# A change to a kernel

A Trainium2 kernel in raw Bass. Each change is traced through the code before it is run; then its result is given, and at the end why.

## The inputs

From the reference program:

~~~python
D_MODEL = 1024
BATCH = 1
SEQ = 1024
DEPTH = 2
DEC_BATCH = 8
DEC_SEQ = 1
PAST_LEN = 256
PAGE_SIZE = 128
N_LAYERS_A = DEPTH // 2
N_LAYERS_B = DEPTH - N_LAYERS_A
HEADS_A = 8
DK_A = 128
DV_A = 128
KEY_W_A = HEADS_A * DK_A
VAL_W_A = HEADS_A * DV_A
QKV_W_A = 2 * KEY_W_A + VAL_W_A
PROJ_W_A = QKV_W_A + VAL_W_A + 2 * HEADS_A
CONV_W = 4
GDN_CHUNK = 64
BRANCH_WINDOWS = (128, 512, 2048)
BRANCH_DILATIONS = (1, 4, 16)
N_BRANCH = 3
HEADS_B = 8
KV_HEADS_B = 2
GQA_B = HEADS_B // KV_HEADS_B
HEAD_DIM_B = 64
Q_W_B = N_BRANCH * HEADS_B * HEAD_DIM_B
KV_W_B = N_BRANCH * 2 * KV_HEADS_B * HEAD_DIM_B
OUT_W_B = HEADS_B * HEAD_DIM_B
Q_BLOCK = 128
D_FF = 4 * D_MODEL
EPS = 1e-6
kernel_name = 'yoco_gdn_dilated_alibi_decoder_step'
_drawn_inputs = setup_inputs
def setup_inputs(seed: int = 0) -> dict:
    key = jax.random.key(seed)
    ks = jax.random.split(key, 24)
    f32 = jnp.float32
    nrm = lambda k, shape, s: jax.random.normal(k, shape, f32) * s
    gain = lambda k, shape: 1.0 + 0.02 * jax.random.normal(k, shape, f32)
    dt = jnp.exp(jax.random.uniform(ks[5], (N_LAYERS_A, HEADS_A), f32, np.log(1e-3), np.log(1e-1)))
    return {
        'x_prompt': nrm(ks[0], (BATCH, SEQ, D_MODEL), 1.0),
        'x_sample': nrm(ks[1], (DEC_BATCH, DEC_SEQ, D_MODEL), 1.0),
        'state_a_rec': nrm(ks[2], (N_LAYERS_A, DEC_BATCH, HEADS_A, DK_A, DV_A), 0.1),
        'state_a_conv': nrm(ks[3], (N_LAYERS_A, DEC_BATCH, CONV_W - 1, QKV_W_A), 1.0),
        'cache_b0_kv': nrm(ks[4], (DEC_BATCH, min(BRANCH_WINDOWS[0], PAST_LEN), 2, KV_HEADS_B, HEAD_DIM_B), 1.0),
        'cache_b1_kv': nrm(ks[6], (DEC_BATCH, min(BRANCH_WINDOWS[1], PAST_LEN), 2, KV_HEADS_B, HEAD_DIM_B), 1.0),
        'cache_b2_kv': nrm(ks[7], (DEC_BATCH, min(BRANCH_WINDOWS[2], PAST_LEN), 2, KV_HEADS_B, HEAD_DIM_B), 1.0),
        'norm_mix': gain(ks[8], (DEPTH, D_MODEL)),
        'norm_mlp': gain(ks[9], (DEPTH, D_MODEL)),
        'w_in_a': nrm(ks[10], (N_LAYERS_A, D_MODEL, PROJ_W_A), D_MODEL ** -0.5),
        'conv_a': nrm(ks[11], (N_LAYERS_A, CONV_W, QKV_W_A), CONV_W ** -0.5),
        'a_log': jnp.log(jax.random.uniform(ks[12], (N_LAYERS_A, HEADS_A), f32, 1.0, 16.0)),
        'dt_bias': dt + jnp.log(-jnp.expm1(-dt)),
        'norm_o_a': gain(ks[13], (N_LAYERS_A, DV_A)),
        'w_out_a': nrm(ks[14], (N_LAYERS_A, VAL_W_A, D_MODEL), VAL_W_A ** -0.5),
        'norm_kv': gain(ks[15], (D_MODEL,)),
        'w_kv': nrm(ks[16], (D_MODEL, KV_W_B), D_MODEL ** -0.5),
        'w_q_b': nrm(ks[17], (N_LAYERS_B, D_MODEL, Q_W_B), D_MODEL ** -0.5),
        'w_o_b': nrm(ks[18], (N_LAYERS_B, OUT_W_B, D_MODEL), OUT_W_B ** -0.5),
        'w_up': nrm(ks[19], (DEPTH, D_MODEL, D_FF), D_MODEL ** -0.5),
        'w_down': nrm(ks[20], (DEPTH, D_FF, D_MODEL), D_FF ** -0.5),
        'norm_final': gain(ks[21], (D_MODEL,)),
    }
def setup_inputs(seed=0):
    import zlib
    import numpy as np
    out = dict(_drawn_inputs(seed))
    spreads = {}
    factors = {'norm_o_a': 4.694, 'norm_kv': 22.384, 'norm_final': 20.314, 'norm_mlp': 3.748}
    for name, (base, spread) in spreads.items():
        noise = np.random.default_rng([zlib.crc32(name.encode()), seed]).standard_normal(out[name].shape)
        drawn = base * np.exp(spread * noise) if base else spread * noise
        out[name] = __import__('jax').numpy.asarray(drawn.astype(out[name].dtype))
    for name, factor in factors.items():
        out[name] = (out[name] * factor).astype(out[name].dtype)
    return out
~~~

## The kernel

This version passes the check below. Parts that the changes do not touch are left out, as marked.

~~~python
from collections import namedtuple
from contextlib import ExitStack, contextmanager
import numpy as np
import concourse.bass as bass
from concourse import mybir
F32 = mybir.dt.float32
F32R = mybir.dt.float32r
BF16 = mybir.dt.bfloat16
ALU = mybir.AluOpType
ACT = mybir.ActivationFunctionType
AXX = mybir.AxisListType.X
P = 128
D_MODEL = 1024
SEQ = 1024
# ... lines 15 to 18 left out
KT = D_MODEL // P
CH = SEQ // P
HALF = 512
NT = SEQ + NS
CUTS = (0, 352, 704, NT)
THIRDS = [slice(CUTS[n], CUTS[n + 1]) for n in range(3)]
HD = 64
# ... lines 26 to 34 left out
UW = 4
# ... lines 36 to 66 left out
def tile_of(i):
    b, tile = 2 - i // 8, i % 8
    return b, tile, i % 2, 1 if b == 2 or (b == 1 and tile % 2 == 0) or tile == 0 else 2
# ... lines 70 to 78 left out
    def __init__(self, eng, sem, room=()):
        self.eng, self.sem = eng, sem
# ... lines 81 to 84 left out
    def value(self, name):
        n = self.n.get(name, self.first(name))
        assert n > 0, name
        return n if self.turn is None else n + self.turn * self.per.get(name, 0)
    def skip(self, name, n=1):
        self.n[name] = self.n.get(name, self.first(name)) + n
    def next(self, name, n=1):
        self.skip(name, n)
        return self.value(name)
    def add(self, name, n=1):
        self.skip(name, n)
        self.last = name
        return n
# ... lines 98 to 113 left out
def build(nc, t):
    ctx = ExitStack()
    made = {}
    def sem(name):
        if name not in made:
            made[name] = ctx.enter_context(nc.semaphore(name))
        return made[name]
    offset = [1152]
    def at(name, shape, dt, where=None, word=4):
        size = int(np.prod(shape[1:])) * word
        if where is None:
            place = offset[0]
            offset[0] += -(-size // 32) * 32
        else:
            place = where[0]
            where[0] += -(-size // 32) * 32
            assert where[0] <= where[1], (name, where)
        return nc.alloc_sbuf_tensor_at(name, list(shape), dt, offset=place)
# ... lines 132 to 147 left out
    region = offset[0]
    END = 229368
# ... lines 150 to 205 left out
    assert a[0] <= region + 4 * 3 * (NT + 4)
    slot_2 = 1152 + 2 * UW * HALF * 4
    first_sq = [at(f"first_sq{n}", [P, UW, SEQ], F32, [slot_2 + n * RING * UW * HALF * 4, END]) for n in range(2)]
    s_state = [at(f"s_state{n}", [P, HEADS // 2, NS, P], F32, [slot_2 + n * RING * UW * HALF * 4, END]) for n in range(2)]
    half = UW * NT * 4
    o_in = at("o_in", [P, UW, NT], F32, [x_start + KT * NT * 4, region])
    x_half = [at(f"x_half{n}", [P, UW, NT], F32, [x_start + n * KT * NT * 4 + half, region]) for n in range(2)]
    a = area()
    a[0] += KT * NT * 4
    u_hi = at("u_hi", [P, UW, NT], F32R, a)
    u_lo = at("u_lo", [P, UW, NT], F32R, a)
    relu = at("relu", [P, 352], F32, a)
    a = [region + 2 * KT * NT * 4 + 1408, END]
# ... lines 219 to 224 left out
    prob_t = at("prob_t", [P, 2, 8, P], F32, a)
    bias = at("bias", [P, 8, 2 * P], F32, a)
    o_out = at("o_out", [P, 2, OW], F32, a)
# ... lines 228 to 234 stand in the diff
    s_q = at("s_q", [P, 4 * BRANCH, NS], F32, a)
    dist = at("dist", [P, 3, P], F32, a)
    slopes = at("slopes", [P, BRANCH, 8], F32, a)
    stats = at("stats", [P, 3, 2, 8], F32, a)
    merge_stats = at("merge_stats", [P, 2, 2, 2, 8], F32, a)
    share = at("share", [P, 4, BRANCH, 8], F32, a)
    total = at("total", [P, 5, 8], F32, a)
    prob = at("prob", [P, 2, 8, 2 * P], F32, [(END - 4 * 2 * 8 * 2 * P) // 32 * 32, END])
    assert a[0] <= (END - 4 * 2 * 8 * 2 * P) // 32 * 32
    q_wide = at("q_wide", [P, 4, SEQ], F32, [(END - 4 * 2 * 8 * 2 * P) // 32 * 32, END])
    a = [region + KT * NT * 4 + 4 * 2 * SEQ, END]
    merge = at("merge", [P, 2, 2, 8 * HD], F32, a)
    a = [region + KT * NT * 4 + 4 * (2 * 2 * SEQ + SEQ), END]
    merged = at("merged", [P, 2, 8 * HD], F32, a)
    out_t = [v_feat[:, n, 0:4 * P] for n in (1, 0)]
    part = at("part", [P, 2, 8 * HD], F32, area(region + 4 * CH * P))
    a = [x_start, region]
    x_b = at("x_b", [P, KT, NT], F32, a)
    u_hi_b = at("u_hi_b", [P, UW, NT], F32R, a)
    u_lo_b = at("u_lo_b", [P, UW, NT], F32R, a)
    a = area()
    x_hi_b = at("x_hi_b", [P, KT, NT], F32R, a)
    x_lo_b = at("x_lo_b", [P, KT, NT], F32R, a)
    layers = (Layer(x, x_hi, x_lo, u_hi, u_lo), Layer(x_b, x_hi_b, x_lo_b, u_hi_b, u_lo_b))
    a = [x_start, x_start + KT * NT * 4]
# ... lines 260 to 268 left out
    psum = ctx.enter_context(nc.psum_tensor("psum", [P, 8, HALF], F32))
# ... lines 270 to 272 left out
    halves = [slice(0, HALF), slice(HALF, SEQ)]
# ... lines 274 to 288 left out
    def hc(h):
        return slice(4 * h, 4 * h + 4)
# ... lines 291 to 316 left out
    def _(sp):
        L = Lane(sp, sem, room=["raw_free", "q_tile_free", "merge_free"])
# ... lines 319 to 343 left out
        def save_x(third):
            sp.wait_ge(sem("x_ready"), L.next("x_ready", KT))
            sp.dma_start(t["x_mid"][:, :, THIRDS[third]], x[:, :, THIRDS[third]]
            ).then_inc(sem("x_saved"), L.add("x_saved", 16))
# ... lines 348 to 354 stand in the diff
            third, tile = divmod(n, 4)
            d = DIL[b]
            sp.wait_ge(sem("product_free"), L.next("product_free"))
# ... lines 358 to 360 left out
        def load_query(i):
            b, tile, par, _ = tile_of(i)
# ... lines 363 to 366 left out
            sp.dma_start(q_tile[:, par], t["q"][:, 4 * b:4 * b + 4, tile * P:(tile + 1) * P]
            ).then_inc(sem(f"part{par}_landed"), L.add(f"part{par}_landed", 16))
        def load_merge(c):
            rows = slice(c * P, (c + 1) * P)
            sp.wait_ge(sem("merge_free"), L.next("merge_free"))
            sp.dma_start(merge[:, c % 2], t["att"][rows, :, 0:8 * HD]
            ).then_inc(sem(f"merge{c % 2}_landed"), L.add(f"merge{c % 2}_landed", 16))
            sp.dma_start(merge_stats[:, c % 2].rearrange("p b m s -> p b (m s)"), t["att"][rows, :, 8 * HD:]
            ).then_inc(sem(f"merge{c % 2}_landed"), L.add(f"merge{c % 2}_landed", 16))
        def attention_traffic():
            for part in range(2):
                weight(U_KVQ + 2, part)
            L.skip("x_ready", 4 * KT)
            for third in range(3):
# ... lines 381 to 387 stand in the diff
            for b in (2, 1):
                store_keys(b)
            for part in range(2):
# ... lines 391 to 445 left out
        for part in range(2):
# ... lines 447 to 466 left out
        for part in range(2):
# ... lines 468 to 483 left out
    def _(act):
        L = Lane(act, sem, room=["square_free"])
        lay = layers[0]
        def split_hi(unit, slot, parts=(0, 1)):
            for part in parts:
                act.wait_ge(sem(f"raw{part}_landed"), L.next(f"raw{part}_landed", 16))
                for k in range(2):
                    done = act.activation(w_hi[:, slot, 2 * part + k], w_raw[:, part, k], ACT.Copy,
                                          scale=gains[:, unit * UW + 2 * part + k:unit * UW + 2 * part + k + 1])
                done.then_inc(sem("weight_half_hi"), L.add("weight_half_hi"))
        def skip(*banks):
            for b in banks:
                L.skip(f"bank{b}_full"), L.skip(f"bank{b}_free")
# ... lines 497 to 504 left out
        def norm_root(third):
# ... lines 506 to 508 left out
            ).then_inc(sem("bank3_free"), L.add("bank3_free"))
# ... lines 510 to 550 left out
        for third, b in enumerate((6, 7, 5)):
            act.wait_ge(sem(f"bank{b}_full"), L.next(f"bank{b}_full"))
            act.activation(ab_feat[:, THIRDS[third]], psum[0:4 * HEADS, b, 0:width(third)], ACT.Copy
            ).then_inc(sem(f"bank{b}_free"), L.add(f"bank{b}_free"))
# ... lines 555 to 560 left out
        act.sem_inc(sem("bank4_free"), L.add("bank4_free"))
# ... lines 562 to 580 left out
        def tap0(head, n, cols):
            act.activation(conv_out(head, n)[:, cols], pre[:, n, cols], ACT.Copy,
                           scale=cw[:, head * 12 + n * 4:head * 12 + n * 4 + 1]
# ... lines 584 to 597 left out
        def front(head):
            last = head == HEADS - 1
            blk = blk_of(head)
            def keys(h):
                for c in range(4 * h, 4 * h + 4):
                    done = act.activation(k_tok[:, c], psum[:, 3 + h, (c % 4) * P:(c % 4 + 1) * P], ACT.Copy,
                                          scale=gt[:, 4, head * CH + c:head * CH + c + 1])
                done.then_inc(sem(f"bank{3 + h}_free"), L.add(f"bank{3 + h}_free"))
            for h in range(2):
                act.wait_ge(sem(f"bank{3 + h}_full"), L.next(f"bank{3 + h}_full"))
# ... lines 608 to 622 left out
            for h in range(2):
                L.skip(f"bank{6 + h}_full")
                act.wait_ge(sem(f"bank{6 + h}_free"), L.next(f"bank{6 + h}_free"))
# ... lines 626 to 637 left out
            for h, b in enumerate((4, 6)):
                act.wait_ge(sem(f"bank{b}_full"), L.next(f"bank{b}_full"))
                act.activation(v_conv[:, halves[h]], psum[:, b], ACT.Square
                ).then_inc(sem(f"bank{b}_free"), L.add(f"bank{b}_free"))
            act.wait_ge(sem("bank6_free"), L.value("bank6_free"))
            act.sem_inc(sem("q_squares_ready"), L.add("q_squares_ready"))
            act.wait_ge(sem("product_free"), L.next("product_free", 3))
        def samples_norms():
            act.wait_ge(sem("s_sums_full"), L.next("s_sums_full"))
            act.activation(s_u[:, 0:2], psum[:, 2, 0:2 * HEADS * NS].rearrange("p (k n) -> p k n", k=2), ACT.Sqrt,
                           bias=eps[:, 0:1]).then_inc(sem("s_norms_ready"), L.add("s_norms_ready"))
# ... lines 649 to 651 left out
        def levels(head):
            last = head == HEADS - 1
            for level in range(1, LEVELS + 1):
# ... lines 655 to 670 left out
                if level == 5:
                    act.activation(s_z[:, head], z_g[:, SEQ:NT], ACT.Copy).then_inc(sem("act_order"), L.add("act_order"))
# ... lines 673 to 689 left out
        def recurrence(head):
# ... lines 691 to 712 left out
                    act.wait_ge(sem("bank7_free"), L.next("bank7_free"))
# ... lines 714 to 720 left out
            act.wait_ge(sem("bank3_free"), L.value("bank3_free"))
            act.dma_start(t["p_rec"][:, head:head + 1], state[:].unsqueeze(1)
            ).then_inc(sem("state_stored"), L.add("state_stored", 16))
            act.wait_ge(sem("bank7_free"), L.next("bank7_free"))
# ... lines 725 to 788 left out
        def attention_layer():
# ... lines 790 to 798 left out
            def keep_values(b, h, bank):
                act.wait_ge(sem(f"bank{bank}_full"), L.next(f"bank{bank}_full"))
                act.activation(v_keys[:, b % 2, hc(h)], psum[:, bank].rearrange("p (c n) -> p c n", n=P), ACT.Copy
                ).then_inc(sem(f"bank{bank}_free"), L.add(f"bank{bank}_free"))
# ... lines 803 to 807 left out
            def turned(cur, hs):
                if cur[3] == 2:
                    act.wait_ge(sem("bank5_full"), L.next("bank5_full"))
                    act.activation(prob_t[:, 0, hc(hs)], psum[:, 5].rearrange("p (c n) -> p c n", n=P), ACT.Copy
                    ).then_inc(sem("bank5_free"), L.add("bank5_free"))
            def exps(step, nxt, hs):
# ... lines 814 to 820 stand in the diff
                                   bias=at_stats[:, 0, n:n + 1], accum_out=at_stats[:, 1, n:n + 1]
                    ).then_inc(sem("probs_ready"), L.add("probs_ready"))
            def store_outputs(cur):
                b, tile, par, _ = cur
# ... lines 825 to 827 left out
                for g in range(2):
                    rows = slice(g * HD, (g + 1) * HD)
                    if b == 1:
                        dst = t["att"][:, 0].rearrange("(n r) w -> n r w", r=4)[
                            par * P + g * HD:par * P + (g + 1) * HD, tile // 2:tile // 2 + 1]
                    else:
                        dst = t["att"][:, 1].rearrange("(n r) w -> n r w", r=16)[:, 2 * tile + g:2 * tile + g + 1]
                    act.dma_start(dst, o_out[rows, par].unsqueeze(1)
                    ).then_inc(sem(f"out{par}_stored"), L.add(f"out{par}_stored", 16))
# ... lines 837 to 839 left out
                act.wait_ge(sem("bank7_full"), L.next("bank7_full")), L.skip("bank7_full")
                act.activation(out_t[step > 16], psum[:, 7], ACT.Copy).then_inc(sem("bank7_free"), L.add("bank7_free"))
# ... lines 842 to 845 left out
            for step in range(STEPS):
                prev = tile_of(step - 2) if step > 1 else None
                cur = tile_of(step - 1) if 0 < step < 25 else None
                nxt = tile_of(step) if step < 24 else None
# ... lines 850 to 896 left out
    def _(pool):
        L = Lane(pool, sem)
# ... lines 899 to 914 left out
        for c in range(CH):
            par = c % 2
            big, sums = merge_stats[:, par, :, 0], merge_stats[:, par, :, 1]
            own = stats[:, (16 + c) % 3]
            pool.wait_ge(sem(f"merge{par}_landed"), L.next(f"merge{par}_landed", 32))
# ... lines 920 to 922 left out
            ).then_inc(sem("pool_order"), L.add("pool_order"))
            pool.tensor_tensor(share[:, 0, 1:3], o3(total[:, 1], 2), big, ALU.subtract
            ).then_inc(sem("pool_order"), L.add("pool_order"))
            pool.wait_ge(sem("pool_order"), L.value("pool_order"))
            pool.sem_inc(sem("share_args_ready"), L.add("share_args_ready"))
            pool.wait_ge(sem("shares_ready"), L.next("shares_ready"))
            pool.tensor_tensor(share[:, 2, 0], share[:, 1, 0], own[:, 1], ALU.mult
            ).then_inc(sem("pool_order"), L.add("pool_order"))
            pool.tensor_tensor(share[:, 2, 1:3], share[:, 1, 1:3], sums, ALU.mult).then_inc(sem("pool_order"), L.add("pool_order"))
            pool.wait_ge(sem("pool_order"), L.value("pool_order"))
            pool.tensor_tensor(total[:, 2], share[:, 2, 0], share[:, 2, 1], ALU.add).then_inc(sem("pool_order"), L.add("pool_order"))
            pool.wait_ge(sem("pool_order"), L.value("pool_order"))
            pool.tensor_tensor(total[:, 3], total[:, 2], share[:, 2, 2], ALU.add).then_inc(sem("total_ready"), L.add("total_ready"))
            pool.wait_ge(sem("weights_ready"), L.next("weights_ready"))
            pool.tensor_tensor(heads(part[:, 0]), heads(merge[:, par, 0]), by_head(share[:, 3, 1]), ALU.mult
            ).then_inc(sem("pool_order"), L.add("pool_order"))
            pool.tensor_tensor(heads(part[:, 1]), heads(merge[:, par, 1]), by_head(share[:, 3, 2]), ALU.mult
            ).then_inc(sem("merge_free"), L.add("merge_free"))
            pool.wait_ge(sem("pool_order"), L.value("pool_order"))
# ... lines 942 to 944 left out
    def _(dve):
        L = Lane(dve, sem, room=["out0_stored", "out1_stored", "head_output_stored", "state_stored"])
        v = dve
        lay = layers[0]
        for name, n in CREDIT.items():
            v.sem_inc(sem(name), n)
# ... lines 951 to 958 left out
        def skip(*banks):
            for b in banks:
                L.skip(f"bank{b}_full"), L.skip(f"bank{b}_free")
        def x_square(third, k):
            total = sq_sums[:, third % 2, 0:width(third)]
            one, two = (sq_part[:, n, 0:width(third)] for n in range(2))
            v.wait_ge(sem("square_ready"), L.next("square_ready"))
            if k == 1:
                v.tensor_tensor(total, one, two, ALU.add).then_inc(sem("square_free"), L.add("square_free", 2))
# ... lines 968 to 977 left out
        def norm_diagonal(third):
            rows = width(third) // 4
            v.wait_ge(sem("bank3_free"), L.next("bank3_free"))
            L.skip("bank3_full")
            v.reciprocal(rs_col[0:rows, third, 1], rs_col[0:rows, third, 0]).then_inc(sem("dve_order"), L.add("dve_order"))
# ... lines 983 to 986 left out
        def norm_scales(third):
            v.wait_ge(sem("bank4_full"), L.next("bank4_full"))
            v.tensor_copy(rs[:, THIRDS[third]], psum[:, 4, 0:width(third)]
            ).then_inc(sem("bank4_free"), L.add("bank4_free"))
# ... lines 991 to 1026 left out
        v.tensor_tensor(w_ab[:], w_ab[:], b3(g_ab[:], KT, 2 * HEADS), ALU.mult).then_inc(sem("dve_order"), L.add("dve_order"))
        v.wait_ge(sem(L.last), L.value(L.last))
        v.tensor_copy(w_ab_split[:, :, 0], w_ab[:]).then_inc(sem("dve_order"), L.add("dve_order"))
# ... lines 1030 to 1046 left out
        ).then_inc(sem("dve_order"), L.add("dve_order"))
# ... lines 1048 to 1050 left out
        for k in range(1, KT):
# ... lines 1052 to 1054 left out
                v.wait_ge(sem("dve_order"), L.value("dve_order"))
            mark = "sample_squares_ready" if k == KT - 1 else "dve_order"
            v.tensor_tensor(sq[:, 1], one, first_sq[k // UW][:, k % UW], ALU.add).then_inc(sem(mark), L.add(mark))
# ... lines 1058 to 1060 left out
        v.memset(pre[:, :, 0:3], 0.0).then_inc(sem("dve_order"), L.add("dve_order"))
        v.wait_ge(sem("bank4_free"), L.next("bank4_free"))
        L.skip("bank4_full")
        v.reciprocal(rs_tok[:, 1], rs_tok[:, 0]).then_inc(sem("dve_order"), L.add("dve_order"))
        v.wait_ge(sem("dve_order"), L.value("dve_order"))
        v.tensor_tensor(sq[:, 0].rearrange("p (c n) -> p c n", n=P), o3(ident[:], CH), b3(rs_tok[:, 1], CH), ALU.mult
        ).then_inc(sem("rs_wide_ready"), L.add("rs_wide_ready"))
        v.reciprocal(s_rs, s_rs).then_inc(sem("dve_order"), L.add("dve_order"))
        v.wait_ge(sem("dve_order"), L.value("dve_order"))
        skip(6, 7)
        v.wait_ge(sem("bank5_free"), L.next("bank5_free"))
        L.skip("bank5_full")
        v.tensor_tensor(s_ab[:], ab_feat[:, SEQ:], s_rs[0:4 * HEADS], ALU.mult).then_inc(sem("dve_order"), L.add("dve_order"))
        v.wait_ge(sem("dve_order"), L.value("dve_order"))
# ... lines 1075 to 1080 left out
        v.tensor_tensor(three[0], turned[:, 0], o3(rs_tok[:, 1], HEADS), ALU.mult).then_inc(sem("dve_order"), L.add("dve_order"))
        v.tensor_tensor(three[1], turned[:, 1], o3(rs_tok[:, 1], HEADS), ALU.mult
        ).then_inc(sem("bank5_free"), L.add("bank5_free"))
        v.wait_ge(sem("bank5_free"), L.value("bank5_free"))
        v.tensor_tensor(three[1], three[1], b3(dtb[:, 1], HEADS, CH), ALU.add).then_inc(sem("dve_order"), L.add("dve_order"))
        v.wait_ge(sem("bank5_full"), L.next("bank5_full"))
        wide = psum[:, 5, 0:P].rearrange("p (m h n) -> p m h n", m=2, n=NS)
        v.tensor_copy(s_three[0], wide[:, 0]).then_inc(sem("dve_order"), L.add("dve_order"))
        v.tensor_tensor(s_three[1], wide[:, 1], b3(dtb[:, 1], HEADS, NS), ALU.add
        ).then_inc(sem("bank5_free"), L.add("bank5_free"))
        v.wait_ge(sem("dve_order"), L.value("dve_order"))
        v.wait_ge(sem("bank5_free"), L.value("bank5_free"))
        v.scalar_tensor_tensor(ab[:, 2], ab[:, 1], -1.0, ab[:, 1], ALU.mult, ALU.max
        ).then_inc(sem("gate_args_ready"), L.add("gate_args_ready"))
        for h, b in enumerate((4, 7)):
            v.wait_ge(sem(f"bank{b}_full"), L.next(f"bank{b}_full"))
            v.tensor_copy(rs[:, halves[h]], psum[:, b]).then_inc(sem(f"bank{b}_free"), L.add(f"bank{b}_free"))
        v.wait_ge(sem("bank4_free"), L.value("bank4_free"))
        v.wait_ge(sem("bank7_free"), L.value("bank7_free"))
# ... lines 1100 to 1102 left out
        v.tensor_scalar(ab[:, 0], ab[:, 0], 1.0, None, ALU.add).then_inc(sem("dve_order"), L.add("dve_order"))
# ... lines 1104 to 1106 left out
        v.reciprocal(beta, ab[:, 0, 0:64]).then_inc(sem("dve_order"), L.add("dve_order"))
        v.reciprocal(s_gate[:, 0], s_three[0]).then_inc(sem("dve_order"), L.add("dve_order"))
        v.scalar_tensor_tensor(ab[:, 2], ab[:, 4], -1.0, ab[:, 3], ALU.add, ALU.subtract
        ).then_inc(sem("dve_order"), L.add("dve_order"))
        v.wait_ge(sem("softplus_log_ready"), L.next("softplus_log_ready"))
        v.wait_ge(sem(L.last), L.value(L.last))
        v.tensor_tensor(ab[:, 5], ab[:, 5], ab[:, 2], ALU.subtract).then_inc(sem("dve_order"), L.add("dve_order"))
        v.wait_ge(sem(L.last), L.value(L.last))
        v.scalar_tensor_tensor(ab[:, 5], ab[:, 1], 0.0, ab[:, 5], ALU.max, ALU.add
        ).then_inc(sem("dve_order"), L.add("dve_order"))
        v.wait_ge(sem(L.last), L.value(L.last))
        v.scalar_tensor_tensor(s_three[3], s_three[5], -1.0, b3(dtb[:, 0], HEADS, NS), ALU.mult, ALU.mult
        ).then_inc(sem("dve_order"), L.add("dve_order"))
# ... lines 1120 to 1125 left out
        v.tensor_copy(g_sum, psum[:, 4, 0:64]).then_inc(sem("bank4_free"), L.add("bank4_free"))
        v.wait_ge(sem("bank7_full"), L.next("bank7_full"))
        v.tensor_copy(e_last, psum[:, 7, 0:64]).then_inc(sem("bank7_free"), L.add("bank7_free"))
        v.wait_ge(sem("bank4_free"), L.value("bank4_free"))
        v.wait_ge(sem("bank7_free"), L.value("bank7_free"))
# ... lines 1131 to 1133 left out
        v.tensor_scalar(e_neg, e_pos, -1.0, None, ALU.mult).then_inc(sem("dve_order"), L.add("dve_order"))
        v.tensor_scalar(g_sum, g_sum, -1.0, None, ALU.mult).then_inc(sem("dve_order"), L.add("dve_order"))
        v.wait_ge(sem(L.last), L.value(L.last))
        v.tensor_copy(g_keep[:], ab[:, 3, 0:64]).then_inc(sem("dve_order"), L.add("dve_order"))
        v.wait_ge(sem(L.last), L.value(L.last))
        def tap(head, n, j, cols):
            out = conv_out(head, n)[:, cols]
            mark = "taps_ready" if j == 3 else "dve_order"
# ... lines 1142 to 1153 left out
            ).then_inc(sem("dve_order"), L.add("dve_order"))
# ... lines 1155 to 1161 left out
        def samples_squares():
            v.wait_ge(sem("s_silu_ready"), L.next("s_silu_ready"))
            for n in range(2):
                out = s_u[:, 2 + n].rearrange("p (h n) -> p h n", n=NS)
                mark = "s_squares_ready" if n else "dve_order"
# ... lines 1167 to 1169 left out
            v.reciprocal(s_u[:, 0:2], s_u[:, 0:2]).then_inc(sem("dve_order"), L.add("dve_order"))
# ... lines 1171 to 1173 left out
                v.tensor_tensor(out, raw, out, ALU.mult).then_inc(sem("dve_order"), L.add("dve_order"))
            v.wait_ge(sem(L.last), L.value(L.last))
            v.tensor_copy(s_u[:, 6:8].rearrange("p k n -> p (k n)").rearrange("p (b m n) -> p m b n", b=4, m=2),
                          s_u[:, 0:2].rearrange("p m (b n) -> p m b n", b=4)).then_inc(sem("dve_order"), L.add("dve_order"))
# ... lines 1178 to 1183 left out
            ).then_inc(sem("dve_order"), L.add("dve_order"))
            v.wait_ge(sem("dve_order"), L.value("dve_order"))
# ... lines 1186 to 1190 left out
            v.tensor_tensor(s_u[:, 3, cols], psum[:, 2, 16:32], gate(1)[:, cols], ALU.mult).then_inc(sem("dve_order"), L.add("dve_order"))
# ... lines 1192 to 1217 left out
        def samples_update(u):
# ... lines 1219 to 1225 left out
            mark = "s_state_ready" if h else "s_half_ready"
# ... lines 1227 to 1273 left out
        def front(head):
# ... lines 1275 to 1277 left out
            hs = slice(head * CH, (head + 1) * CH)
# ... lines 1279 to 1281 left out
            for h in range(2):
                v.wait_ge(sem("k_squares_ready"), L.next("k_squares_ready"))
                mark = "k_sums_ready" if h else "dve_order"
# ... lines 1285 to 1291 left out
            for h in range(2):
                v.wait_ge(sem(f"bank{6 + h}_full"), L.next(f"bank{6 + h}_full"))
                v.tensor_tensor(dec[:, hc(h)], psum[:, 6 + h].rearrange(four, n=P), o3(msk[:], 4), ALU.min
                ).then_inc(sem(f"bank{6 + h}_free"), L.add(f"bank{6 + h}_free"))
# ... lines 1296 to 1310 left out
            for p, b in enumerate((3, 6, 4, 5)):
                v.wait_ge(sem(f"bank{b}_full"), L.next(f"bank{b}_full"))
                both = psum[:, b].rearrange("p (c m n) -> p m c n", m=2, n=P)
                two = slice(2 * p, 2 * p + 2)
# ... lines 1315 to 1317 left out
                ).then_inc(sem(f"bank{b}_free"), L.add(f"bank{b}_free"))
# ... lines 1319 to 1324 left out
            def values(h, b):
                v.wait_ge(sem(f"bank{b}_full"), L.next(f"bank{b}_full"))
                v.tensor_tensor(v_tok[:, hc(h)], psum[:, b].rearrange(four, n=P), b3(col[:, 2, hc(h)], 4), ALU.mult
                ).then_inc(sem(f"bank{b}_free"), L.add(f"bank{b}_free"))
# ... lines 1329 to 1407 left out
        def recurrence(head):
            last = head == HEADS - 1
            nxt = head + 1
# ... lines 1411 to 1447 left out
            for c in range(CH):
# ... lines 1449 to 1451 left out
                ).then_inc(sem("bank4_free"), L.add("bank4_free"))
# ... lines 1453 to 1455 left out
                ).then_inc(sem("bank5_free"), L.add("bank5_free"))
# ... lines 1457 to 1459 left out
                ).then_inc(sem("bank3_free"), L.add("bank3_free"))
# ... lines 1461 to 1575 left out
        def attention_layer():
# ... lines 1577 to 1580 left out
            def take(b, tiles, tile, third, n, bank, wide=False):
                d = DIL[b]
                w = prompt_width(third)
                def by_class(ap):
                    return ap.rearrange("p (r i) -> p i r", r=d)[:, prompt(third, d)]
                src = psum[:, bank, 0:w].rearrange("p (i r) -> p i r", r=d)
                scale = rs[:, prompt(third)].rearrange("p (i r) -> p i r", r=d)
# ... lines 1588 to 1597 stand in the diff
                    v.scalar_tensor_tensor(by_class(q_wide[:, tile]), src, HD ** -0.5, scale, ALU.mult, ALU.mult
                    ).then_inc(sem(mark), L.add(mark))
                else:
                    if stored[n % 2]:
                        v.wait_ge(sem(f"q{n % 2}_stored"), L.next(f"q{n % 2}_stored", 16))
                    stored[n % 2] = 1
                    v.scalar_tensor_tensor(q_stage[:, n % 2, 0:w].rearrange("p (r i) -> p i r", r=d), src, HD ** -0.5,
                                           scale, ALU.mult, ALU.mult).then_inc(sem(mark), L.add(mark))
# ... lines 1606 to 1611 left out
            def kv_ready():
                v.wait_ge(sem("dve_order"), L.value("dve_order"))
                v.wait_ge(sem("product_free"), L.value("product_free"))
                v.sem_inc(sem("kv_ready"), L.add("kv_ready"))
            for n in range(12):
                stage_begin(n)
                if n in (1, 6):
                    split_lo(U_KVQ + 2 + (n == 6), 2 + (n == 6))
# ... lines 1620 to 1629 stand in the diff
                if n in (1, 6):
                    split_lo(U_KVQ + 4 + (n == 6), (n == 6) * 1)
                third, tile = divmod(n, 4)
                take(2, 4, tile, third, n, TAKES[n % 6], True)
            def bias_of(b):
                v.wait_ge(sem(L.last), L.value(L.last))
                for kt, which in (((0, 0), (1, 1)) if b < 2 else ((1, 2),)):
                    v.tensor_tensor(bias[:, :, kt * P:(kt + 1) * P], o3(dist[:, which], 8), b3(slopes[:, b], 8),
                                         ALU.mult).then_inc(sem("dve_order"), L.add("dve_order"))
# ... lines 1639 to 1658 stand in the diff
                v.wait_ge(sem("bank6_full"), L.next("bank6_full"))
                v.tensor_copy(prob_t[:, 1, hc(hs)], psum[:, 6].rearrange("p (c n) -> p c n", n=P)
                ).then_inc(sem("bank6_free"), L.add("bank6_free"))
            def outputs(step, prev):
                par = prev[2]
                v.wait_ge(sem(f"out{par}_stored"), L.next(f"out{par}_stored", 32))
                v.tensor_copy(o_out[:, par, 8 * HD:], stats[:, (step - 2) % 3].rearrange("p m s -> p (m s)")
# ... lines 1666 to 1668 left out
                v.tensor_copy(o_out[:, par, 0:8 * HD], psum[:, 7]).then_inc(sem("out_taken"), L.add("out_taken"))
            def chunk_maxima(c):
                par = c % 2
                big = merge_stats[:, par, :, 0]
                v.wait_ge(sem(f"merge{par}_landed"), L.next(f"merge{par}_landed", 32))
# ... lines 1674 to 1692 left out
            def merge_low(c):
                toks = slice(c * P, (c + 1) * P)
                v.wait_ge(sem("merge_hi_ready"), L.next("merge_hi_ready"))
                v.tensor_tensor(u_lo_b[:, :, toks], psum[:, 0].rearrange("p (c n) -> p c n", n=P), f(u_hi_b[:, :, toks]),
                                ALU.subtract).then_inc(sem("bank0_free"), L.add("bank0_free"))
# ... lines 1698 to 1723 left out
            def samples_outputs():
# ... lines 1725 to 1731 left out
                v.sem_inc(sem("decode_done"), L.add("decode_done"))
# ... lines 1733 to 1753 left out
            for step in range(STEPS):
                prev = tile_of(step - 2) if step > 1 else None
                cur = tile_of(step - 1) if 0 < step < 25 else None
                nxt = tile_of(step) if step < 24 else None
# ... lines 1758 to 1822 left out
    def _(pe):
        L = Lane(pe, sem, room=["product_free", "out_taken"] + [f"bank{b}_free" for b in range(8)])
# ... lines 1825 to 1850 left out
        def transposes(bank, pairs, began=None):
            pe.wait_ge(sem(f"bank{bank}_free"), L.next(f"bank{bank}_free"))
# ... lines 1853 to 1859 left out
            done.then_inc(sem(f"bank{bank}_full"), L.add(f"bank{bank}_full"))
        def norm_sums(third):
            rows = width(third) // 4
            pe.wait_ge(sem("square_free"), L.next("square_free", KT))
            pe.wait_ge(sem("bank3_free"), L.next("bank3_free"))
# ... lines 1865 to 1868 left out
        def norm_wide(third):
            rows = width(third) // 4
            pe.wait_ge(sem("rs_wide_ready"), L.next("rs_wide_ready"))
            pe.wait_ge(sem("bank4_free"), L.next("bank4_free"))
# ... lines 1873 to 1900 left out
        def dense(head, first, last):
            for m in range(first, last):
# ... lines 1903 to 1909 left out
                if k == 0 and bank > 2:
                    L.skip("product_free")
                    pe.wait_ge(sem(f"bank{bank}_free"), L.next(f"bank{bank}_free"))
# ... lines 1913 to 1919 left out
        for b in (6, 7, 5):
            pe.wait_ge(sem(f"bank{b}_free"), L.next(f"bank{b}_free"))
        pe.wait_ge(sem("w_ab_ready"), L.next("w_ab_ready"))
        for k in range(KT):
# ... lines 1924 to 1928 left out
            for third, b in enumerate((6, 7, 5)):
# ... lines 1930 to 1932 left out
                if k == KT - 1:
                    done.then_inc(sem(f"bank{b}_full"), L.add(f"bank{b}_full"))
# ... lines 1935 to 1938 left out
        pe.wait_ge(sem("bank4_free"), L.next("bank4_free"))
# ... lines 1940 to 1945 left out
        for b in (6, 7):
            pe.wait_ge(sem(f"bank{b}_free"), L.next(f"bank{b}_free"))
            L.skip(f"bank{b}_free", -1)
        pe.wait_ge(sem("bank5_free"), L.next("bank5_free"))
# ... lines 1950 to 2008 left out
        def front(head):
# ... lines 2010 to 2012 left out
            def scores(p, b):
                pe.wait_ge(sem(f"bank{b}_free"), L.next(f"bank{b}_free"))
                for c in (2 * p, 2 * p + 1):
                    lo = (c % 2) * 2 * P
                    mm(psum[:, b, lo:lo + P], chunk(k, c), chunk(k, c), start=True, stop=True)
                    done = mm(psum[:, b, lo + P:lo + 2 * P], chunk(k, c), chunk(q, c), start=True, stop=True)
                done.then_inc(sem(f"bank{b}_full"), L.add(f"bank{b}_full"))
# ... lines 2020 to 2023 left out
            for h in range(2):
                pe.wait_ge(sem(f"bank{6 + h}_free"), L.next(f"bank{6 + h}_free"))
# ... lines 2026 to 2029 left out
                done.then_inc(sem(f"bank{6 + h}_full"), L.add(f"bank{6 + h}_full"))
# ... lines 2031 to 2071 left out
        def quads(bank, at_col, lhs, rhs):
            for p in range(CH // 2):
                cols = slice(at_col + p * HD, at_col + (p + 1) * HD)
                for r, rows in enumerate((top, bottom)):
                    for c, out in enumerate((top, bottom)):
                        done = mm(psum[out, bank + r, cols], lhs[rows, c, p], rhs(rows, c, p), start=True, stop=True,
                                  tile_position=(r * HD, c * HD))
# ... lines 2079 to 2089 left out
        def last_corner():
            for c in range(CH):
                done = mm(psum[top, 6, c * HD:(c + 1) * HD], corner[:, c], inv_t[bottom, c, HD:P], start=True, stop=True,
                          tile_position=(HD, 0))
# ... lines 2094 to 2144 left out
        def recurrence(head):
# ... lines 2146 to 2156 left out
            for c in range(CH):
# ... lines 2158 to 2160 left out
                for b, lhs in ((4, k), (6, q)):
                    pe.wait_ge(sem(f"bank{b}_free"), L.next(f"bank{b}_free"))
                    mm(psum[:, b, 0:P], lhs[:, toks], state[:], start=True, stop=True
                    ).then_inc(sem(f"bank{b}_full"), L.add(f"bank{b}_full"))
# ... lines 2165 to 2169 left out
                pe.wait_ge(sem("bank5_free"), L.next("bank5_free"))
# ... lines 2171 to 2174 left out
                pe.wait_ge(sem("bank3_free"), L.next("bank3_free"))
# ... lines 2176 to 2239 left out
        def attention_layer():
# ... lines 2241 to 2280 left out
            def output_step(m):
# ... lines 2282 to 2284 left out
                if k == 0:
# ... lines 2286 to 2291 left out
                    if tile == 0:
                        pe.wait_ge(sem("bank0_free"), 1 + (3, 6, 8)[third])
# ... lines 2294 to 2300 left out
                done = mm(out, wlo, u_hi_b[:, k, cols], start=False, stop=k == UW - 1)
                if k == UW - 1:
                    done.then_inc(sem("product_full"), L.add("product_full"))
            def scores(nxt, hs):
# ... lines 2305 to 2320 stand in the diff
                for kt in range(2 - nk, 2):
                    transposes(5 + kt, [prob[:, par, n, kt * P:(kt + 1) * P] for n in range(4 * hs, 4 * hs + 4)],
                               began if kt == 1 else None)
            def apply(cur):
                b, tile, par, nk = cur
                for kt in range(2 - nk, 2):
                    pe.wait_ge(sem(f"bank{5 + kt}_free"), L.next(f"bank{5 + kt}_free")), L.skip(f"bank{5 + kt}_free", -1)
                pe.wait_ge(sem("out_taken"), L.next("out_taken"))
                for kt in range(2 - nk, 2):
                    turned = prob_t[:, kt].rearrange("p (j g) c -> p g j c", g=2)
                    for g in range(2):
                        rows = slice(g * HD, (g + 1) * HD)
                        done = mm(psum[rows, 7].rearrange("p (j c) -> p j c", j=4), v_keys[:, b % 2, tile + kt - 1, rows],
                                  turned[:, g], start=kt == 2 - nk, stop=kt == 1, tile_position=(0, g * HD))
# ... lines 2335 to 2348 left out
            def samples_scores():
                pe.wait_ge(sem("s_keys_ready"), L.next("s_keys_ready", 9))
                pe.wait_ge(sem("bank1_free"), L.next("bank1_free"))
                for n in range(NS):
                    rows, lo = slice(n % 4 * 32, n % 4 * 32 + 32), n // 4 * 256
# ... lines 2354 to 2371 left out
            for step in range(STEPS):
                cur = tile_of(step - 1) if 0 < step < 25 else None
                nxt = tile_of(step) if step < 24 else None
# ... lines 2375 to 2398 left out
                if step < 23:
                    scores(tile_of(step + 1), 0)
# ... lines 2401 to 2409 left out
            for m in range(output_done(3 * STEPS), 96):
                if m == 40:
                    for free in ("bank6_free", "out_taken"):
                        pe.wait_ge(sem(free), L.next(free)), L.skip(free, -1)
# ... lines 2414 to 2421 stand in the diff
        mlp(True)
        attention_layer()
        mlp(False)
# ... lines 2425 to 2428 left out
def pack(i):
# ... lines 2430 to 2476 left out
    def keys(kv):
# ... lines 2478 to 2539 left out
~~~

## The check

Each version is built for the chip and then run in the instruction-level simulator with its race detector on. The run must end, and the outputs must be finite and agree with the reference within bounds. A version can fail by a data race, a semaphore race, a deadlock, NaN or inf, wrong values, a read of memory that it has not written, or a refusal by the build. The simulator fills memory that was never written with NaN and refuses most reads of bytes that still belong to an earlier tile.

## Change 1, to the kernel above

~~~diff
--- before.py
+++ after.py
@@ -228,7 +228,7 @@
     q_tile = at("q_tile", [P, 2, 4, P], F32, a)
     assert a[0] <= region + KT * NT * 4
     a = area(region + KT * NT * 4)
-    k_mask = at("k_mask", [P, 2, 2, SEQ], F32, a)
+    k_feat = at("k_feat", [P, 2, SEQ], F32, a)
     v_feat = at("v_feat", [P, 2, SEQ], F32, a)
     q_stage = at("q_stage", [P, 2, CUTS[1]], F32, a)
     s_kv = at("s_kv", [P, 2 * BRANCH, NS], F32, a)
@@ -348,7 +348,7 @@
         def store_keys(b):
             for g in range(2):
                 rows = slice(g * HD, (g + 1) * HD)
-                sp.dma_start(t["p_k"][rows, b], k_mask[rows, b % 2, g]
+                sp.dma_start(t["p_k"][rows, b], k_feat[rows, b % 2]
                 ).then_inc(sem("kv_stored"), L.add("kv_stored", 16))
             sp.dma_start(t["p_v"][:, b], v_feat[:, b % 2]).then_inc(sem("kv_stored"), L.add("kv_stored", 16))
         def store_query(b, n):
@@ -381,7 +381,7 @@
                 save_x(third)
             for part in range(2):
                 weight(U_KVQ + 3, part)
-            sp.wait_ge(sem("k_zeroed"), L.next("k_zeroed"))
+            sp.wait_ge(sem("k_begun"), L.next("k_begun"))
             for dst, name in ((dist, "dist"), (slopes, "slopes")):
                 sp.dma_start(dst[:], t[name]).then_inc(sem("small_landed"), L.add("small_landed", 16))
             sp.wait_ge(sem("kv_ready"), L.next("kv_ready"))
@@ -814,7 +814,6 @@
                 _, _, par, nk = nxt
                 at_stats = stats[:, step % 3]
                 cols = slice((2 - nk) * P, 2 * P)
-                skip(*((3, 4) if nk == 2 else (3 + hs,)))
                 act.wait_ge(sem("max_ready"), L.next("max_ready"))
                 for n in range(4 * hs, 4 * hs + 4):
                     act.activation(prob[:, par, n, cols], prob[:, par, n, cols], ACT.Exp,
@@ -1588,10 +1587,7 @@
                 mark = "dve_order" if third == 2 else "product_free"
                 v.wait_ge(sem("product_full"), L.next("product_full"))
                 if tiles == 2 and tile == 0:
-                    for g in range(2):
-                        rows = slice(g * HD, (g + 1) * HD)
-                        done = v.tensor_tensor(by_class(k_mask[rows, b % 2, g]), src[rows], scale[rows], ALU.mult)
-                        done.then_inc(sem(mark if g else "dve_order"), L.add(mark if g else "dve_order"))
+                    v.tensor_tensor(by_class(k_feat[:, b % 2]), src, scale, ALU.mult).then_inc(sem(mark), L.add(mark))
                 elif tiles == 2:
                     v.tensor_tensor(by_class(v_feat[:, b % 2]), src, scale, ALU.mult).then_inc(sem(mark), L.add(mark))
                 elif wide:
@@ -1620,10 +1616,8 @@
                 third, tile = divmod(n, 4)
                 take(2 - tile // 2, 2, tile % 2, third, n, TAKES[n % 6])
                 if n == 0:
-                    for g in range(2):
-                        v.memset(k_mask[(1 - g) * HD:(2 - g) * HD, :, g], 0.0).then_inc(sem("dve_order"), L.add("dve_order"))
                     v.wait_ge(sem(L.last), L.value(L.last))
-                    v.sem_inc(sem("k_zeroed"), L.add("k_zeroed"))
+                    v.sem_inc(sem("k_begun"), L.add("k_begun"))
             kv_ready()
             skip(3, 4, 3, 4)
             for n in range(12):
@@ -1639,20 +1633,16 @@
                 v.wait_ge(sem(L.last), L.value(L.last))
             def biased(nxt, hs):
                 _, _, par, nk = nxt
-                if nk == 1:
-                    v.wait_ge(sem(f"bank{3 + hs}_full"), L.next(f"bank{3 + hs}_full"))
-                    v.tensor_tensor(prob[:, par, hc(hs), P:2 * P], psum[:, 3 + hs].rearrange("p (n c) -> p n c", n=4),
-                                    bias[:, hc(hs), P:2 * P], ALU.add).then_inc(sem(f"bank{3 + hs}_free"), L.add(f"bank{3 + hs}_free"))
-                    return
-                for j in (2 * hs, 2 * hs + 1):
-                    v.wait_ge(sem(f"bank{3 + j % 2}_full"), L.next(f"bank{3 + j % 2}_full"))
-                    two = slice(2 * j, 2 * j + 2)
-                    v.tensor_tensor(prob[:, par, two], psum[:, 3 + j % 2].rearrange("p (g c) -> p g c", g=2),
-                                    bias[:, two], ALU.add).then_inc(sem(f"bank{3 + j % 2}_free"), L.add(f"bank{3 + j % 2}_free"))
+                cols = slice((2 - nk) * P, 2 * P)
+                def by_group(ap):
+                    return ap.rearrange("p (j g) c -> p g j c", g=2)
+                v.wait_ge(sem("scores_full"), L.next("scores_full"))
+                v.tensor_tensor(by_group(prob[:, par, hc(hs), cols]),
+                                psum[:, 3:5, 0:2 * nk * P].rearrange("p g (j c) -> p g j c", j=2),
+                                by_group(bias[:, hc(hs), cols]), ALU.add).then_inc(sem("scores_free"), L.add("scores_free"))
             def maxima(step, nxt, hs):
                 _, _, par, nk = nxt
-                for j in range(2):
-                    v.wait_ge(sem(f"bank{3 + j}_free"), L.value(f"bank{3 + j}_free"))
+                v.wait_ge(sem("scores_free"), L.value("scores_free"))
                 v.tensor_reduce(stats[:, step % 3, 0, hc(hs)], prob[:, par, hc(hs), (2 - nk) * P:2 * P], AXX, ALU.max,
                                 negate=True).then_inc(sem("max_ready"), L.add("max_ready"))
             def turned(hs):
@@ -2305,16 +2295,21 @@
                 b, tile, par, nk = nxt
                 if hs == 0:
                     pe.wait_ge(sem(f"part{par}_landed"), L.next(f"part{par}_landed", 16))
-                keys = k_mask[:, b % 2, :, (tile + 1 - nk) * P:(tile + 1) * P]
+                cols = slice((tile + 1 - nk) * P, (tile + 1) * P)
+                if nxt == tile_of(0) and hs == 0:
+                    for free in ("bank3_free", "bank4_free"):
+                        pe.wait_ge(sem(free), L.next(free)), L.skip(free, -1)
+                else:
+                    pe.wait_ge(sem("scores_free"), L.next("scores_free"))
                 for j in (2 * hs, 2 * hs + 1):
-                    bank = hs if nk == 1 else j % 2
-                    if nk == 2 or j % 2 == 0:
-                        pe.wait_ge(sem(f"bank{3 + bank}_free"), L.next(f"bank{3 + bank}_free"))
-                    lo = (j % 2) * 2 * P if nk == 1 else 0
-                    done = mm(psum[:, 3 + bank, lo:lo + 2 * nk * P].rearrange("p (g c) -> p g c", g=2), q_tile[:, par, j], keys,
-                              start=True, stop=True)
-                    if nk == 2 or j % 2:
-                        done.then_inc(sem(f"bank{3 + bank}_full"), L.add(f"bank{3 + bank}_full"))
+                    lo = j % 2 * nk * P
+                    for g in range(2):
+                        rows = slice(g * HD, (g + 1) * HD)
+                        for h in range(2):
+                            part = slice(h * HD, (h + 1) * HD)
+                            done = mm(psum[part, 3 + g, lo:lo + nk * P], q_tile[rows, par, j, part], k_feat[rows, b % 2, cols],
+                                      start=True, stop=True, tile_position=(g * HD, h * HD))
+                done.then_inc(sem("scores_full"), L.add("scores_full"))
             def turn(cur, hs, began):
                 _, _, par, nk = cur
                 pe.wait_ge(sem("probs_ready"), L.next("probs_ready", 4))
@@ -2414,8 +2409,9 @@
                 if m == 44:
                     merge_turn(CH - 1)
                 if m == 48:
-                    for free in ("bank5_free", "bank0_free", "bank3_free", "bank4_free"):
+                    for free in ("bank5_free", "bank0_free"):
                         pe.wait_ge(sem(free), L.next(free)), L.skip(free, -1)
+                    pe.wait_ge(sem("scores_free"), L.next("scores_free"))
                 output_step(m)
                 if m % UW == UW - 1:
                     stage_end(*divmod(m // UW, 8))
~~~

### Trace

1. Hunks in order.
 - Hunk 1: `k_mask` [P,2,2,SEQ] becomes `k_feat` [P,2,SEQ] at `region + KT*NT*4`. Everything allocated after it from the same cursor moves.
 - Hunk 2: `store_keys` reads `k_feat[rows, b % 2]`.
 - Hunk 3: SP waits on `k_begun` instead of `k_zeroed`.
 - Hunk 4: ACT drops its skip of banks 3 and 4 in `exps`.
 - Hunk 5: `take` writes keys in one VectorE op with one increment.
 - Hunk 6: the two memsets go; `k_begun` is raised after product 0.
 - Hunk 7: `biased` reads banks 3 and 4 together; `maxima` waits on `scores_free`.
 - Hunk 8: `scores` issues 64x64 tiled matmuls, with `scores_full`/`scores_free`.
 - Hunk 9: the m == 48 gate waits on `scores_free` instead of banks 3 and 4.

2. Hunk 8, tile geometry. For each j, g, h: the stationary operand is `q_tile[rows, par, j, part]` (64 partitions, 64 columns), the moving operand is `k_feat[rows, b % 2, cols]`, and the output is `psum[part, 3 + g, lo:lo + nk*P]`. The row tile is g*64, matching the operands' start partition; the column tile is h*64, matching the output's. Could two row tiles write one bank at once? g = 0 writes bank 3 only and g = 1 writes bank 4 only. The Trainium skill's PSUM page permits different column tiles in one bank on disjoint partitions and forbids different row tiles there. `3 + g` keeps this inside the rule.

3. Hunk 8, accumulate bits. Each matmul has `start=True, stop=True`. The j = 2hs+1 write to the same bank and quadrants clears bits and not data, and nothing accumulates later, so the j = 2hs values stay. Width is at most 256 columns per matmul, 512 per bank at nk = 2.

4. Hunk 7, indices. Head n = 2j + g. `by_group` splits `hc(hs)` (4 heads) as (j g) and orders it g, j, c. The PSUM view is `p g (j c) -> p g j c` with j = 2 over `0:2*nk*P`. For nk = 1: c = 128, `lo` is 0 or 128, and prob columns are 128:256. For nk = 2: c = 256, `lo` is 0 or 256. Both agree with `lo = j % 2 * nk * P`. There is one PSUM input and one SBUF input, both fp32. The Advanced page allows reading several banks in one instruction. Legal.

5. Semaphore counts. There are 24 tiles x 2 halves = 48 score groups. Group 1 (`tile_of(0)`, hs 0) peeks `bank3_free` and `bank4_free`. Group 2 waits `scores_free` 1, a middle group 25 waits 24, and the last, 48, waits 47. VectorE adds 1 per `biased`, giving 48; the m == 48 gate takes the 48th. `scores_full` rises once per group, on the last matmul, and matmuls complete in program order. The old full/free increments, waits and ACT skips for banks 3 and 4 leave together, so the lanes stay aligned as far as the lines show. Whether any left-out code in the step loop uses banks 3 or 4 cannot be seen.

6. Hunks 3, 5, 6. For n = 0, third is 0, so `mark` is `product_free` and it is incremented once, as before. The `L.last` wait therefore appears to target `product_free`, unless the hidden tail of `take` adds another mark. `kv_ready` waits on `product_free` too, at its later value. `k_begun` is raised at the same place as `k_zeroed` was. The memsets are no longer needed, since each matmul contracts only its own 64 rows. Every column of `k_feat` is written by the three thirds before `kv_ready`.

7. Hunk 1, addresses. Offsets are taken from B = `region + KT*NT*4`, where the cursor restarts directly before `k_feat`. Old layout:
 - `k_mask` 2*2*1024*4 = 16384, so [0, 16384)
 - `v_feat` [16384, 24576)
 New layout:
 - `k_feat` [0, 8192)
 - `v_feat` [8192, 16384)
 - `q_stage` 2*352*4 = 2816, to 19200
 - `s_kv` 192, to 19392
 - `s_q` 384, to 19776
 - `dist` 1536, to 21312
 - `slopes` 96, to 21408
 - `stats` 192, to 21600
 - `merge_stats` 256, to 21856
 - `share` 384, to 22240
 - `total` 160, to 22400
 (NS = 8 and BRANCH = 3: `2*HEADS*NS` fills the 128 columns, and `share[:, 0, 1:3]` completes three branches.) There is no space problem.

8. Which aliases use absolute offsets and were not in the diff? `a = [region + KT * NT * 4 + 4 * 2 * SEQ, END]` puts `merge` at B + 8192, size 8192: [8192, 16384). Before, that was exactly `k_mask[:, 1]`, branch 1's keys. Now it is exactly `v_feat`. `a = [region + KT * NT * 4 + 4 * (2 * 2 * SEQ + SEQ), END]` puts `merged` at B + 20480, size 4096: [20480, 24576). Before, that was `v_feat[:, 1]`. Now `merged[:, 0]` = [20480, 22528) covers the tail of `dist` and all of `slopes`, `stats`, `merge_stats`, `share` and `total`.

9. Are these live together? `out_t = [v_feat[:, n, 0:4 * P] for n in (1, 0)]`, and ACT writes `out_t[step > 16]` from bank 7. For step > 16 that is `v_feat[:, 0, 0:512]` = [8192, 10240). `merge[:, 0, 0]` is 512 fp32 = 2048 bytes at 8192: the same bytes. `load_merge(c)` for even c fills them by DMA, gated in its printed lines only by `merge_free`, which Pool raises after its multiply by `merge[:, par, 1]`. Nothing in that gate refers to ACT's `out_t` copy.

10. Following the merge. Pool's chunk c multiplies `merge[:, par, 0]` after `weights_ready`. ACT's branch-0 copies to `out_t` at later steps (17 to 25) write those bytes. ACT's copy waits on `bank7_full`, a PE event, not on Pool's read or SP's load. The SP prefetch of chunk 2 into slot 0 and an ACT `out_t` write have no printed edge between them.

11. Second collision. `merged[:, 0]` is the even chunk's merge result; its writer is in left-out lines. Its bytes hold `stats[:, (16 + c) % 3]`, which `exps` writes through `accum_out` and Pool reads, `merge_stats`, which SP loads for the next chunk, and `share`/`total`, which Pool writes. In its printed lines, `load_merge` of the next `merge_stats` has only `merge_free` before it. If some accesses happen to be ordered, the contents are still destroyed: running maxima and sums become merged outputs.

12. Could hidden waits order all of it? The old layout kept `merge`, `out_t`, `merged` and the small statistics apart during the merge: `merge` lay in keys, `out_t[1]` in `v_feat[:, 0]`, `merged` in `v_feat[:, 1]`, and the statistics beyond 24576. Nothing needed these cross-engine edges, and the diff adds none.

13. Weighing. The tiled scores, their counts and the grouped add hold on the printed lines. The fault is the shrunken key buffer under two fixed offsets. It is met in the merge, from about step 17: a DMA load and Pool reads against ACT writes in the same bytes, then `merged` over statistics that several engines use. Unordered accesses on different engines should be reported by the race detector before the final comparison. The forecast is a data race.

Verdict before the run: it fails with a data race (chance of passing: 4 in 100).

### Result

The version failed with a data race.

~~~text
RaceCondition: Single-core race (core 0)
READ(merge_143) without proper synchronization with prior op WRITE(v_feat_131) which is Activation instruction #1243, but this READ is only synchronized with Activation instructions through #1240.
Prior Instruction I-2698 : ACT Activation wait:S[bank7_full]>=124 out=[dt.float32@v_feat_131_set:[[2048, 128], [1, 512]]] in=[dt.float32@psum_set+3584:[[4096, 128], [1, 512]], 0, 1, 0] func=ActivationFunctionType.Copy  update:S[bank7_free]++1
Current Instruction I-3436 :  PL TensorTensor wait:S[weights_ready]>=1 out=[dt.float32@part_145_set:[[1024, 128], [1, 512]]] in=[dt.float32@merge_143_set:[[2048, 128], [1, 512]], dt.float32@share_139_set+80:[[96, 128], [1, 8], [0, 64]]] op=AluOpType.mult  update:S[pool_order]++1
~~~

## Trying a fix

Steps 8 to 10 found it: Pool's I-3436 reads `merge_143`, which now lies on `v_feat_131`, written by ACT's I-2698 (#1243) from bank 7; Pool is synchronized only through #1240. Restoring 8192 bytes behind `k_feat` separates `merge` and also step 11's `merged`; new waits would not save overwritten data.

~~~diff
--- before.py
+++ after.py
@@ -230,4 +230,5 @@
     a = area(region + KT * NT * 4)
     k_feat = at("k_feat", [P, 2, SEQ], F32, a)
+    a[0] += 4 * 2 * SEQ
     v_feat = at("v_feat", [P, 2, SEQ], F32, a)
     q_stage = at("q_stage", [P, 2, CUTS[1]], F32, a)
~~~

`v_feat` returns to B + 16384 and the small tensors to B + 24576 and beyond, so `merge` at [8192, 16384) is clear of them and `merged` covers only `v_feat[:, 1]`. The total equals the passing layout, so the space asserts should hold. The remaining risk is a later fault in the grouped scores or the gate at `m == 48`; their counts of 48 agree, and the run reached the merge without an earlier report, so a pass is likely. Chance of passing: 88 in 100.

The patched version passed the check.

The run confirms that the layout was the fault and, taken together, that the grouped scores pass in the simulator; the patched version was not run on a chip. The patch cures the overlap and adds no order. It gives up the 8192 bytes that the smaller key buffer freed. "new waits would not save overwritten data" is too wide for `merge` and `out_t`: no run tried ordering that pair. `merge` and `merged` keep fixed starts.

## Why change 1 failed

The deciding rule, from the message, is that accesses of different engines to the same bytes must be ordered where at least one of them writes. In the first kernel `k_mask[:, 1]` occupied `merge`'s bytes and `v_feat` began after them, so this pair needed no edge. A chip would likely be harmed too (not run): the Trainium skill's architecture page says that engines run in parallel and that unsynchronised access to the same memory is a real hazard.

The trace in hindsight. The forecast was right. Step 8 decided it by comparing the unmoved fixed offsets with the recounted layout, and step 9 named the exact bytes. Step 10's "17 to 25" rests on a left-out caller: if the copy follows `cur`, the last is step 24, since `cur` needs `step < 25`. Step 10 stressed chunk 2's prefetch, whereas the message names Pool's read of chunk 0. Step 11's second overlap was real in the layout, but the writer of `merged` is left out; the patched version lacks the overlap, because `merged` lies again on `v_feat[:, 1]` and `stats` starts beyond B + 24576. The pass of the patched version settles in the simulator the doubts of steps 5 and 6 about left-out code.

To carry over. When a buffer in a running-offset layout changes size, recompute every later buffer and compare it with each alias placed at a fixed byte offset, even where no line of that alias changed. A new overlap is safe only where the accesses to the shared bytes are ordered and no contents still needed are overwritten.
